# A change to a kernel

A Trainium2 kernel in Tile. Each change is traced through the code before it is run; then its result is given, and at the end why.

## The inputs

From the reference program:

~~~python
D_MODEL = 2048
BATCH = 1
SEQ = 256
DEPTH = 2
D_FOURIER = D_MODEL // 2
FOURIER_GROUPS = 8
FOURIER_GROUP_DIM = D_FOURIER // FOURIER_GROUPS
V_HEAD_DIM = 128
D_ATTN = D_MODEL // 2
N_HEADS = D_ATTN // V_HEAD_DIM
QK_NOPE_DIM = 128
QK_ROPE_DIM = 64
QK_HEAD_DIM = QK_NOPE_DIM + QK_ROPE_DIM
Q_LORA_RANK = D_MODEL // 4
KV_LORA_RANK = D_MODEL // 8
D_MIX = D_FOURIER + D_ATTN
IN_SPLITS = (D_FOURIER, D_FOURIER, Q_LORA_RANK, KV_LORA_RANK, QK_ROPE_DIM, D_ATTN)
D_IN = sum(IN_SPLITS)
ROPE_THETA = 10000.0
Q_BLOCK = 128
NORM_EPS = 1e-6
DEEPNORM_ALPHA = (2 * DEPTH) ** 0.25
DEEPNORM_BETA = (8 * DEPTH) ** -0.25
DEPTH_2 = 1
N_META = 16
POOL_WIDTH = D_MODEL // 2
POOL_WINDOWS = (2, 4, 8, 16)
N_POOL_GROUPS = len(POOL_WINDOWS)
POOL_GROUP_DIM = POOL_WIDTH // N_POOL_GROUPS
CONV_WIDTH = D_MODEL // 2
CONV_KERNEL = 31
D_FF = 4 * D_MODEL
IN_COLS = POOL_WIDTH + 2 * CONV_WIDTH + 2 * D_MODEL
RMS_EPS = 1e-6
LN_EPS = 1e-5
_drawn_inputs = setup_inputs
def setup_inputs(seed=0):
    out = dict(first_inputs(seed))
    for name, value in second_inputs(seed + 1).items():
        if name != "x":
            out[name + "_2"] = value
    return out
def setup_inputs(seed=0):
    import zlib
    import numpy as np
    out = dict(_drawn_inputs(seed))
    spreads = {}
    factors = {'b_ada': 6.314,
     'q_norm': 8.0,
     'w_q_b': 3.469,
     'kv_norm': 8.0,
     'b_dw_2': 3.34,
     'conv_ln_b_2': 6.497}
    for name, (base, spread) in spreads.items():
        noise = np.random.default_rng([zlib.crc32(name.encode()), seed]).standard_normal(out[name].shape)
        drawn = base * np.exp(spread * noise) if base else spread * noise
        out[name] = __import__('jax').numpy.asarray(drawn.astype(out[name].dtype))
    for name, factor in factors.items():
        out[name] = (out[name] * factor).astype(out[name].dtype)
    return out
~~~

## The kernel

This version passes the check below. Parts that the changes do not touch are left out, as marked.

~~~python
import math
from collections import deque
from contextlib import ExitStack
import numpy as np
import concourse.bass as bass
import concourse.tile as tile
from concourse import mybir
from concourse._compat import with_exitstack
F32 = mybir.dt.float32
F32R = mybir.dt.float32r
I32 = mybir.dt.int32
AF = mybir.ActivationFunctionType
# ... lines 13 to 15 left out
D = 2048
T = 256
KT = D // 128
H = 8
NM = 16
TM = T + NM
# ... lines 22 to 33 stand in the diff
C_COLS = 514
class Stream:
    def __init__(self, nc, raw_pool, hl_pool):
        self.nc, self.raw_pool, self.hl_pool = nc, raw_pool, hl_pool
        self.dmas, self.pieces = [], []
        self.n_dma = self.n_split = 0
        self.raw, self.ready = {}, deque()
    def push(self, src, shape, pieces):
        self.dmas.append((src, shape))
        for p in pieces:
            self.pieces.append((len(self.dmas) - 1, p))
    def dma_to(self, n):
# ... lines 46 to 52 stand in the diff
                raw = raw.rearrange("p (a b c) -> p a b c", a=shape[0], b=shape[1])
            if isinstance(src, list):
                for i, part in enumerate(src):
                    self.nc.sync.dma_start(out=raw[:, i], in_=part)
            else:
                self.nc.sync.dma_start(out=raw, in_=src)
            self.raw[self.n_dma] = raw
            self.n_dma += 1
    def split(self):
        i, fn = self.pieces[self.n_split]
        self.dma_to(i + RAW_BUFS)
        got = fn(self.raw[i])
        if got is not None:
            self.ready.append(got)
        self.n_split += 1
    def advance(self, n=LAG):
        while len(self.ready) < n and self.n_split < len(self.pieces):
            self.split()
    def take(self, ahead=True):
        self.advance(1)
        got = self.ready.popleft()
        if ahead:
            self.advance()
        return got
@with_exitstack
def body(ctx: ExitStack, tc: tile.TileContext, a: dict):
    nc = tc.nc
    out = a["out"]
    pool = lambda name, bufs, **kw: ctx.enter_context(tc.tile_pool(name=name, bufs=bufs, **kw))
    const = pool("const", 1)
# ... lines 83 to 89 stand in the diff
    psm = pool("psm", 6, space=PSUM)
    pss = pool("pss", 2, space=PSUM)
    act, dve, pe, gps = nc.scalar, nc.vector, nc.tensor, nc.gpsimd
    def t2(dt=F32R, name="t2"):
        return t2_p.tile([128, 2, TM], dt, name=name, tag="t2")
# ... lines 95 to 101 stand in the diff
        if side:
            return pss.tile([128, 512], F32, name="bs", tag="bs")
        return psm.tile([128, 512], F32, name="bm", tag="bm")
    def flat(t):
        return t.rearrange("p a t -> p (a t)")
    def tt(o, i0, i1, op, eng=None):
        (eng or dve).tensor_tensor(out=o, in0=i0, in1=i1, op=op)
    def stt(o, i0, s, i1, op0, op1, eng=None):
        (eng or dve).scalar_tensor_tensor(out=o, in0=i0, scalar=s, in1=i1, op0=op0, op1=op1)
    def ts(o, i0, s1, op0, s2=None, op1=None, eng=None):
        if op1 is None:
            (eng or dve).tensor_scalar(out=o, in0=i0, scalar1=s1, scalar2=None, op0=op0)
        else:
            (eng or dve).tensor_scalar(out=o, in0=i0, scalar1=s1, scalar2=s2, op0=op0, op1=op1)
    def split(hi, lo, src):
        act.copy(out=hi, in_=src)
        tt(lo, src, hi.bitcast(F32), ALU.subtract)
    def mm(o, l, r, start, stop):
        pe.matmul(o, l, r, start=start, stop=stop)
# ... lines 121 to 126 left out
        new = (lambda dt=F32: sm(w, dt)) if w <= 4 else (lambda dt=F32: t1_p.tile([128, TM], dt, name="t1", tag="t1")[:, :w])
# ... lines 128 to 142 left out
    S = Stream(nc, raw_p, hl_p)
    def hl(n, wide=False):
        if wide:
            return flat(t2(name="hi"))[:, :n], flat(t2(name="lo"))[:, :n]
        return (
            hl_p.tile([128, 768], F32R, name="hi", tag="hi")[:, :n],
            hl_p.tile([128, 768], F32R, name="lo", tag="lo")[:, :n],
        )
    def piece(k, c=slice(None), wide=False):
        def fn(raw):
            src = raw[:, k, c]
            h, l = hl(src.shape[-1], wide)
            split(h, l, src)
            return h, l
        return fn
    def plain(w, k0, nk, c0, n):
# ... lines 159 to 174 stand in the diff
            h, l = hl(768)
            for o, s0, w in ((0, 0, 128), (512, 128, 64)):
                src = raw[:, k].rearrange("p (h e) -> p h e", h=4)[:, :, s0:s0 + w]
                hv = h[:, o:o + 4 * w].rearrange("p (h e) -> p h e", h=4)
                lv = l[:, o:o + 4 * w].rearrange("p (h e) -> p h e", h=4)
                split(hv, lv, src)
            return h, l
# ... lines 182 to 190 stand in the diff
        return got
    W_IN_GROUPS = [
        (2048, [("cq", i) for i in range(4)] + [("ckv", i) for i in range(2)]),
# ... lines 194 to 197 left out
        (2816, [("kr", 0)] + [("z", 8 + i) for i in range(5)]),
        (3520, [("z", 13 + i) for i in range(3)]),
    ]
    def group_cols(g):
        c, tiles = [], 0
        for key in g[1]:
            m = 64 if key[0] == "kr" else 128
            c.append((tiles, m, key))
            tiles += m
        return c, tiles
    cst = const.tile([128, C_COLS], F32, name="cst")
    ident = cst[:, C_ID:C_ID + 128]
    ones = const.tile([128, 128], F32, name="ones")
    vcol = const.tile([128, V_ROWS], F32, name="vcol")
    cact = const.tile([128, KT], F32, name="cact")
# ... lines 213 to 215 left out
    modc = [const.tile([128, 2, KT], F32, name=f"modc{l}") for l in range(2)]
# ... lines 217 to 225 left out
    def gemm_T(tiles, kts, mov, consume, mode="pair", before=None, pump=None):
        banks = {}
        for ki, k in enumerate(kts):
            if before is not None:
                before(k)
            h, l = S.take()
            xm = mov(k)
            first, last = ki == 0, ki == len(kts) - 1
            for i, (c0, m, key) in enumerate(tiles):
                if first:
                    banks[i] = bank()
                b = banks[i]
                wh, wl = h[:, c0:c0 + m], l[:, c0:c0 + m]
                if mode == "pair":
                    mm(b[:m].rearrange("p (a t) -> p a t", a=2), wh, xm[:, :, :T], first, False)
                    mm(b[:m, T:], wl, xm[:, 0, :T], False, last)
                else:
                    n = T if mode == "one" else TM
                    mm3(b[:m, :n], wh, wl, xm[:, 0, :n], xm[:, 1, :n], first, last)
                if last:
                    consume(key, b, m)
            if pump is not None:
                pump()
    def gemm_B(kts, st, consume, before=None, pump=None, tail=0, after_half=None):
        for hf in range(2):
            banks = {}
            def go(ki, nb, h, l, toks):
                xs = st(kts[ki])
                first, last = ki == 0, ki == len(kts) - 1
# ... lines 255 to 279 left out
    class Side:
        def __init__(self):
            self.q = deque()
        def add(self, g):
            self.q.append(g)
        def pump(self, n=1):
            while self.q and n:
                try:
                    next(self.q[0])
                    n -= 1
                except StopIteration:
                    self.q.popleft()
# ... lines 292 to 294 left out
    side = Side()
# ... lines 296 to 317 left out
    def transposes(j):
        b = bank(side=True)
        for kk in range(2):
            kt = 2 * j + kk
            for tk in range(2):
                src = pieces[tk, kt // 4][:, (kt % 4) * 128:(kt % 4 + 1) * 128]
                o = kk * 256 + tk * 128
                pe.transpose(b[:, o:o + 128], src, ident)
        return b
    def ada_reduce_cols(acc, n, dst):
        b = bank(side=True)
        for i in range(n):
            mm(b[:, i:i + 1], acc[:, i * 128:(i + 1) * 128], ones[:, 0:1], True, True)
        dve.tensor_copy(dst, b[:, :n])
    def ada_reduce_rows(acc, dst):
        for i in range(4):
            b = bank(side=True)
# ... lines 335 to 346 stand in the diff
            act.activation(out=raw, in_=raw, func=AF.Identity, scale=w)
            tt(acc, acc, raw, ALU.add, eng=gps)
        else:
            stt(acc, raw, w, acc, ALU.mult, ALU.add)
    class AdaPart:
        def __init__(self, l, part, done):
# ... lines 353 to 369 stand in the diff
        while finished:
            p = finished.popleft()
            p.done(p.acc)
# ... lines 373 to 389 stand in the diff
        else:
            split(view(t[rows, 0, :width]), view(t[rows, 1, :width]), src)
    def prod(l, o, x, xc, y, yc, start, stop):
        if WHOLE[l]:
            mm(o, x[:, 0, xc], y[:, 0, yc], start, stop)
        else:
            mm3(o, x[:, 0, xc], x[:, 1, xc], y[:, 0, yc], y[:, 1, yc], start, stop)
    cs, fold_pending = {}, deque()
    def fourier_blocks(l, g0):
        got = []
        def cs_piece(raw):
# ... lines 401 to 421 left out
    def layer(l, after_x):
# ... lines 423 to 428 left out
        kr = {}
        def ztile(i):
            if i // 2 not in zp:
                zp[i // 2] = t2(F32, name="zz")
            return zp[i // 2][:, i % 2, :T]
# ... lines 434 to 460 left out
        def ctile(i):
            if i // 2 not in cf:
                cf[i // 2] = t2(F32, name="cf")
            return cf[i // 2][:, i % 2, :T]
# ... lines 465 to 543 left out
        def mk_q(key, b, m):
            kind, i = key
# ... lines 546 to 560 left out
        def project(hf, pump=None):
            tiles = [(512 + 128 * j, 128, ("qr", 2 * hf + j)) for j in range(2)]
            tiles += [(128 * i, 128, ("qn", 4 * hf + i)) for i in range(4)]
            gemm_T(tiles, range(4), lambda k: c2[k], mk_q, mode="one", pump=pump)
# ... lines 565 to 647 left out
        def consume(key, full):
            kind, i = key
            if kind == "z":
                mk_z(i, full)
            elif kind == "u":
                mk_u(i, full)
            elif kind == "kr":
                mk_kr(full)
        hT = {}
        def modulate(kt, src):
            f = t1()
            ts(f[:, :T], src, modc[l][:, 1, kt:kt + 1], ALU.mult, modc[l][:, 0, kt:kt + 1], ALU.add)
            hT[kt] = t2(name="hT")
            split(hT[kt][:, 0, :T], hT[kt][:, 1, :T], f[:, :T])
        def group_events(gi, pump):
            if gi == 0:
                side.add(rms_gen())
            if gi == 3:
# ... lines 666 to 746 stand in the diff
        side.add(att_gen(0))
        project(1, pump=lambda: side.pump(2))
        side.add(att_gen(4))
        if l == 1:
            setup_block2()
        def need(k):
            while k not in yT:
                side.pump(1)
                assert side.q or k in yT
        sts = [stats_tile() for _ in range(2)]
        gb = []
# ... lines 758 to 764 stand in the diff
            p = hf * 2 + nb
            c = slice(p * 512, (p + 1) * 512)
            t = flat(t2(F32, name="yt"))[:, :512]
            ada_finish()
            tt(t, b, gate[l][:, c], ALU.mult)
            stt(x[tk][:, c], x[tk][:, c], ALPHA, t, ALU.mult, ALU.add)
            ln_stats(tk, sts[tk], p)
            if p == 3:
                mu, r = ln_finish(sts[tk], 1e-6)
                for p in range(4):
                    c = slice(p * 512, (p + 1) * 512)
# ... lines 776 to 781 left out
        side.drain()
# ... lines 783 to 802 left out
    def scaled_input(vbase, meta):
        hT = {}
        def before(k):
            if k % 2:
                return
            for j in ((0, 1, 2) if k == 0 else (k // 2 + 2,)):
                if j >= 8:
                    continue
                b = transposes(j)
                for kk in range(2):
                    kt = 2 * j + kk
                    f = t1()
                    ts(f[:, :T], b[:, kk * 256:kk * 256 + 256], vc(vbase, kt), ALU.mult)
                    hT[kt] = t2(name="hT")
                    o = NM if meta else 0
                    split(hT[kt][:, 0, o:o + T], hT[kt][:, 1, o:o + T], f[:, :T])
                    if meta:
                        gps.tensor_copy(hT[kt][:, :, :NM], late["metaT"][:, kt])
        return hT, before
    W2_GROUPS = []
    keys = [(n, i) for n, c in (("zp", 8), ("v", 8), ("g", 8), ("ga", 16), ("gb", 16)) for i in range(c)]
    for i in range(0, 56, 6):
        W2_GROUPS.append((i * 128, keys[i:i + 6]))
    OUT_GROUPS = [(0, 6), (6, 6), (12, 4)]
# ... lines 827 to 837 stand in the diff
            while sh < w:
                n = t2(F32, name="sw")
                tt(n[:, :, 2 * sh - 1:TM], s[:, :, 2 * sh - 1:TM], s[:, :, sh - 1:TM - sh], ALU.add)
                s, sh = n, sh * 2
                yield
            f = t2(F32, name="pd")
            stt(f[:, :, :T], s[:, :, NM:TM], 1.0 / w, z[:, :, NM:TM], ALU.mult, ALU.subtract)
            yield
            for i in range(2):
                t = t2(name="dT")
                split(t[:, 0, :T], t[:, 1, :T], f[:, i, :T])
                dT[2 * g + i] = t
            yield
        POOL_CT = (1, 4, 6)
# ... lines 852 to 858 stand in the diff
                        t = t1()
                        act.activation(out=t[:, :T], in_=src, func=AF.Identity, scale=w)
                        tt(cv[:, ct], cv[:, ct], t[:, :T], ALU.add, eng=gps)
                    else:
                        stt(cv[:, ct], src, w, cv[:, ct], ALU.mult, ALU.add)
                if j % 2:
                    yield
            conv_done.append(len(cts))
        conv_done = []
        wdw = late["wdw"]
        def conv_ln_gen():
# ... lines 870 to 893 left out
            for ct in range(8):
# ... lines 895 to 901 left out
                stt(f[:, :T], h[:, :T], 1.0, pre[:, :T], ALU.add, ALU.mult)
                cT[ct] = t2(name="cT")
                split(cT[ct][:, 0, :T], cT[ct][:, 1, :T], f[:, :T])
                yield
        def consume(key, b, m):
            kind, i = key
            if kind == "zp":
                if i % 2 == 0:
                    zt[i // 2] = t2(F32, name="zt")
                act.copy(out=zt[i // 2][:, i % 2, :], in_=b[:, :TM])
# ... lines 912 to 922 stand in the diff
                    conv.add(conv_gen((2, 4, 3)))
                    conv.add(conv_gen((5, 6, 7)))
            else:
                if i not in th:
                    th[i] = t2(F32, name="th")
                f = t1()
                fin_pair(b, m)(f[:, :T])
                act.activation(out=th[i][:, 0 if kind == "ga" else 1, :T], in_=f[:, :T], func=AF.Tanh, scale=0.5)
        conv = Side()
        def pump():
            side.pump()
            conv.pump()
        for gi, g in enumerate(W2_GROUPS):
            tiles, _ = group_cols(g)
            gemm_T(tiles, range(KT), (lambda k: hT[k]) if gi < 4 else (lambda k: hT[k][:, :, NM:]), consume,
                   mode="meta" if gi < 4 else "pair", before=before if gi == 0 else None, pump=pump)
        hT.clear()
        side.drain()
# ... lines 941 to 967 left out
        def cons_b(n, b, m):
            y = half(b)
            mb = t1()
            stt(mb[:, :T], th[n][:, 1, :T], 1.0, y, ALU.add, ALU.mult)
            s = t1()
            tt(s[:, :T], mb[:, :T], th[n][:, 0, :T], ALU.add)
            mT[n] = t2(name="mT")
            split(mT[n][:, 0, :T], mT[n][:, 1, :T], s[:, :T])
            th.pop(n)
        conv.add(conv_ln_gen())
        for i0, n in OUT_GROUPS:
            tiles = [(128 * i, 128, i0 + i) for i in range(n)]
            gemm_T(tiles, range(8), lambda k: yp[k], cons_a, pump=lambda: conv.pump(1))
        conv.drain()
# ... lines 982 to 988 stand in the diff
            c = slice(p * 512, (p + 1) * 512)
            sq_sum(b, ss[tk][:, p:p + 1])
            tt(og[tk][:, c], b, gpost[:, c], ALU.mult)
            if p == 3:
                r = rms_x(tk, ss[tk])
                for p in range(4):
                    c = slice(p * 512, (p + 1) * 512)
                    stt(x[tk][:, c], og[tk][:, c], r, x[tk][:, c], ALU.mult, ALU.add)
                rms_pieces(tk)
# ... lines 998 to 1006 stand in the diff
            def cons_up(n, b, m):
                f = t1()
                fin_pair(b, m)(f[:, :T])
                r = t1()
                stt(r[:, :T], f[:, :T], 0.0, f[:, :T], ALU.max, ALU.mult)
                rT[n] = t2(name="rT")
                split(rT[n][:, 0, :T], rT[n][:, 1, :T], r[:, :T])
            def cons_down(hf, tk, nb, b):
                p = hf * 2 + nb
                c = slice(p * 512, (p + 1) * 512)
                f = acc[tk][:, c]
# ... lines 1018 to 1024 left out
                tt(f, f, gpost[:, c], ALU.mult)
                if p == 3:
                    r = rms_x(tk, ss[tk])
                    for p in range(4):
                        c = slice(p * 512, (p + 1) * 512)
                        o = flat(t2(F32, name="ot"))[:, :512]
                        stt(o, acc[tk][:, c], r, x[tk][:, c], ALU.mult, ALU.add)
                        nc.sync.dma_start(out=out[0, tk * 128:(tk + 1) * 128, c], in_=o)
            for i0, n in OUT_GROUPS:
# ... lines 1034 to 1063 stand in the diff
            while extra and n:
                extra.popleft()()
                n -= 1
        go(lead)
        for i, m in enumerate(main):
            m()
            if i % every == every - 1:
# ... lines 1071 to 1109 stand in the diff
        for gp in range(2):
            src = a["w_pool_grp"][0][2 * gp:2 * gp + 2].rearrange("g (k p) n -> p (g k) n", p=128)
            def fn(i):
                def f(raw):
                    r = raw[:, 2 * i:2 * i + 2].rearrange("p k n -> p (k n)")
                    h, l = hl(512)
                    split(h, l, r)
                    return h, l
                return f
            main.append(lambda src=src: S.push(src, [4, 256], [fn(0), fn(1)]))
# ... lines 1120 to 1123 left out
        for j in range(4):
            for i0, n in OUT_GROUPS:
                main += blocks(a["w_up"][0], 0, KT, j * D + i0 * 128, n * 128)
            main += blocks_B(a["w_down"][0], 16 * j, TAIL if j == 3 else 0)
        for m in main:
            m()
    def setup_early():
        crow = t1()[:KT, :128]
        nc.scalar.dma_start(out=crow, in_=a["c"].rearrange("o (j p) -> (o j) p", p=128))
        nc.scalar.dma_start(out=cst, in_=a["cst"])
# ... lines 1134 to 1145 stand in the diff
        dve.tensor_copy(ct, b[:, :KT])
        th = t1()[:, :KT]
# ... lines 1148 to 1155 stand in the diff
        ts(hcg, vcol[:, V_CG:V_CG + 16], 0.5, ALU.mult)
        pi = t1_p.tile([128, T], I32, name="pi", tag="t1")
        nc.scalar.dma_start(out=pi, in_=a["positions"].to_broadcast([128, T]))
        ang, k, q = t1()[:, :T], t1()[:, :T], t1()[:, :T]
        dve.tensor_copy(ang, pi)
        ts(ang, ang, cst[:, C_FREQ:C_FREQ + 1], ALU.mult)
        ts(k, ang, 1.0 / TWO_PI, ALU.mult, 12582912.0, ALU.add)
        ts(k, k, -12582912.0, ALU.add)
# ... lines 1164 to 1177 left out
    def setup_block2():
# ... lines 1179 to 1181 left out
        for ct in range(8):
            pe.transpose(b[:, ct * 32:ct * 32 + 31], wraw[:31, ct * 128:(ct + 1) * 128], ident[:31, :31])
        wdw = t1()[:, :248].rearrange("p (c j) -> p c j", c=8)
# ... lines 1185 to 1191 left out
        ts(v[:NM], ss[:NM], 1.0 / D, ALU.mult, 1e-6, ALU.add)
        r = sm()
        rsqrt(r, v, NM)
        ts(mraw[:NM, :D], mraw[:NM, :D], r[:NM], ALU.mult)
        b = bank(side=True)
        for kt in range(KT):
            pe.transpose(b[:, kt * NM:(kt + 1) * NM], mraw[:NM, kt * 128:(kt + 1) * 128], ident[:NM, :NM])
        g = t1()
        tt(g[:, :T].rearrange("p (k m) -> p k m", k=KT), b[:, :T].rearrange("p (k m) -> p k m", k=KT),
           vcol[:, V_GMIX:V_GMIX + KT].unsqueeze(2).to_broadcast([128, KT, NM]), ALU.mult)
# ... lines 1202 to 1208 stand in the diff
    layer(1, rms_pieces)
    block2()
    mlp()
    assert S.n_split == len(S.pieces) and not S.ready
_IN = ["x", "c", "positions", "w_ada", "b_ada", "w_in", "q_norm", "w_q_b", "kv_norm", "w_kv_b", "w_fmix", "w_out",
       "ln_g", "ln_b"]
_IN2 = ["meta", "g_pre_mix", "w_in", "w_pool_grp", "pool_scale", "w_pool_out", "w_dw", "b_dw", "conv_ln_g",
        "conv_ln_b", "w_conv_out", "w_o", "g_post_mix", "g_pre_mlp", "w_up", "w_down", "g_post_mlp"]
# ... lines 1217 to 1250 left out
~~~

## The check

Each version is built for the chip and then run in the instruction-level simulator with its race detector on. The run must end, and the outputs must be finite and agree with the reference within bounds. A version can fail by a data race, a semaphore race, a deadlock, NaN or inf, wrong values, a read of memory that it has not written, or a refusal by the build. The simulator fills memory that was never written with NaN and refuses most reads of bytes that still belong to an earlier tile. Tile gives a tile its slot at its first write; tiles of one tag take their slots in the order in which the code first writes them, while other ready work may be reordered; a deadlock over slots is found when the kernel is built. The race detector takes semaphore waits and drains, with what follows from them, as order. Queue order serves between TensorE's matmuls and transposes, except in the row-tile case below; on another engine it does not order a compute instruction's write after an earlier compute instruction's read, whatever the distance. It also counts as data races, when nothing orders them, two engines on one PSUM bank and 32-partition quadrant, reads included; two matmuls from different row tiles of one tiling mode into one bank and quadrant; and two Pool instructions in which different Q7 cores both read or both write the same 16 partitions, the cores being counted from each operand's start partition. A wait on an engine's compute instruction covers its earlier compute instructions. Most reads of SBUF or PSUM bytes last written under another tensor's name are refused, padding included.

## Change 1, to the kernel above

~~~diff
--- before.py
+++ after.py
@@ -22,12 +22,19 @@
 QK_SCALE = 1.0 / math.sqrt(192)
 ALPHA = 4.0 ** 0.25
 TWO_PI = 2.0 * math.pi
-LAG = 2
+LAG = 3
+RAW = 2048
 RAW_BUFS = 5
 TAIL = 4
 WHOLE = (True, True)
-GATE0 = 9
-ADA_MERGE = (0, 2, 1)
+K_BLOCKS = (((0, 4), (4, 4), (8, 4), (12, 4)), ((0, 4), (4, 4), (8, 4), (12, 4)))
+GATE0 = 0
+LATE = 0
+EARLY = 8
+ADA_MERGE = (8, 1, 1)
+GATE_MERGE = (0, 1, 1)
+MOD_MERGE = (0, 1, 1)
+GATE1 = 0
 V_QN, V_KVN, V_PS, V_BDW, V_CG, V_CB, V_GMIX, V_GMLP = 0, 8, 12, 20, 28, 36, 44, 60
 V_ROWS = 76
 C_ID, C_ROT, C_DUP, C_DUPS, C_FREQ, C_SGN = 0, 128, 256, 384, 512, 513
@@ -46,7 +53,7 @@
         while self.n_dma < min(n, len(self.dmas)):
             src, shape = self.dmas[self.n_dma]
             size = int(np.prod(shape))
-            raw = self.raw_pool.tile([128, 2048], F32, name="raw", tag="raw")[:, :size]
+            raw = self.raw_pool.tile([128, RAW], F32, name="raw", tag="raw")[:, :size]
             if len(shape) == 2:
                 raw = raw.rearrange("p (a b) -> p a b", a=shape[0])
             elif len(shape) == 3:
@@ -83,7 +90,7 @@
     raw_p = pool("raw", RAW_BUFS)
     hl_p = pool("hl", LAG + 1)
     x_p = pool("x", 1)
-    t2_p = pool("t2", 39)
+    t2_p = pool("t2", 33)
     t1_p = pool("t1", 7)
     b8_p = pool("b8", 4)
     sm_p = pool("sm", 4)
@@ -95,7 +102,7 @@
     def t1():
         return t1_p.tile([128, TM], F32, name="t1", tag="t1")
     def b8():
-        return b8_p.tile([128, 8 * (TM + 14)], F32, name="b8", tag="b8")
+        return b8_p.tile([128, D], F32, name="b8", tag="b8")
     def sm(w=1, dt=F32):
         return sm_p.tile([128, 4], dt, name="sm", tag="sm", bufs=20)[:, :w]
     def bank(side=False):
@@ -159,16 +166,17 @@
         src = w[k0 * 128:(k0 + nk) * 128, c0:c0 + n].rearrange("(k p) n -> p k n", p=128)
         S.push(src, [nk, n], [piece(k) for k in range(nk)])
     def blocks(w, k0, k1, c0, n):
-        nk = min(4, 2048 // n, k1 - k0)
-        return [lambda k=k: plain(w, k, nk, c0, n) for k in range(k0, k1, nk)]
+        nk = min(4, RAW // n, k1 - k0)
+        return [lambda k=k: plain(w, k, min(nk, k1 - k), c0, n) for k in range(k0, k1, nk)]
     def blocks_B(w, k0, tail=0):
         got = []
         for hf in range(2):
-            for k in range(0, KT, 2):
-                src = w[(k0 + k) * 128:(k0 + k + 2) * 128, hf * 1024:(hf + 1) * 1024].rearrange("(k p) n -> p k n", p=128)
+            nk = RAW // 1024
+            for k in range(0, KT, nk):
+                src = w[(k0 + k) * 128:(k0 + k + nk) * 128, hf * 1024:(hf + 1) * 1024].rearrange("(k p) n -> p k n", p=128)
                 pcs = [piece(kk, slice(nb * 512, nb * 512 + 512), hf == 1 and k + kk >= KT - tail)
-                       for kk in range(2) for nb in range(2)]
-                got.append(lambda src=src, pcs=pcs: S.push(src, [2, 1024], pcs))
+                       for kk in range(nk) for nb in range(2)]
+                got.append(lambda src=src, pcs=pcs: S.push(src, [nk, 1024], pcs))
         return got
     def wq_piece(k):
         def fn(raw):
@@ -182,9 +190,10 @@
         return fn
     def proj_blocks(l, hf):
         got = []
-        for k in (0, 2):
-            src = a["w_q_b"][l][k * 128:(k + 2) * 128, hf * 768:(hf + 1) * 768].rearrange("(k p) n -> p k n", p=128)
-            got.append(lambda src=src: S.push(src, [2, 768], [wq_piece(0), wq_piece(1)]))
+        nk = RAW // 768
+        for k in range(0, 4, nk):
+            src = a["w_q_b"][l][k * 128:(k + nk) * 128, hf * 768:(hf + 1) * 768].rearrange("(k p) n -> p k n", p=128)
+            got.append(lambda src=src: S.push(src, [nk, 768], [wq_piece(i) for i in range(nk)]))
         for q in (0, 1):
             src = a["w_kv_b"][l][:, hf * 1024 + q * 512:hf * 1024 + (q + 1) * 512].rearrange("(k p) n -> p k n", p=128)
             got.append(lambda src=src: S.push(src, [2, 512], [piece(0), piece(1)]))
@@ -335,12 +344,13 @@
             mm(b, ones, acc[:, i * 512:(i + 1) * 512], True, True)
             act.copy(out=dst[:, i * 512:(i + 1) * 512], in_=b)
     def acc_tile(l, part):
-        acc = b8()[:, :D]
+        acc = b8()
         gps.memset(acc, 0.0)
         gps.dma_start(out=acc[0:1, :], in_=a["b_ada"][l:l + 1, part * D:(part + 1) * D])
         return acc
-    ADA0_DVE = 320
-    ADA_DVE = 1152
+    ADA_PE = ((2, 0), (0, 0))
+    ADA_SHARE = (0.625, 0.5625)
+    ADA_DVE = 0.5625
     def ada_add(acc, raw, kt, on_pool):
         w = cact[:, kt:kt + 1]
         if on_pool:
@@ -353,17 +363,20 @@
             self.l, self.part, self.done, self.acc = l, part, done, None
         def blocks(self):
             got = []
+            n = min(RAW, D)
             for kt in range(KT):
-                src = a["w_ada"][self.l][kt * 128:(kt + 1) * 128, self.part * D:(self.part + 1) * D]
-                def fn(raw, kt=kt):
-                    if kt == 0:
-                        ada_finish()
-                        self.acc = acc_tile(self.l, self.part)
-                    for c, on_pool in ((slice(0, ADA_DVE), False), (slice(ADA_DVE, D), True)):
-                        ada_add(self.acc[:, c], raw[:, c], kt, on_pool)
-                    if kt == KT - 1:
-                        finished.append(self)
-                got.append(lambda src=src, fn=fn: S.push(src, [D], [fn]))
+                for c0 in range(0, D, n):
+                    src = a["w_ada"][self.l][kt * 128:(kt + 1) * 128, self.part * D + c0:self.part * D + c0 + n]
+                    def fn(raw, kt=kt, c0=c0):
+                        if kt == 0 and c0 == 0:
+                            ada_finish()
+                            self.acc = acc_tile(self.l, self.part)
+                        cut = int(ADA_DVE * n)
+                        for lo, hi, on_pool in ((0, cut, False), (cut, n, True)):
+                            ada_add(self.acc[:, c0 + lo:c0 + hi], raw[:, lo:hi], kt, on_pool)
+                        if kt == KT - 1 and c0 + n == D:
+                            finished.append(self)
+                    got.append(lambda src=src, fn=fn: S.push(src, [n], [fn]))
             return got
     finished = deque()
     def ada_finish():
@@ -373,17 +386,80 @@
     gate = {}
     def gate_done(l):
         def fn(acc):
-            gate[l] = b8()[:, :D]
+            gate[l] = b8()
             ada_reduce_rows(acc, gate[l])
         return fn
-    def mod_done(l, part):
-        def fn(acc):
-            ada_reduce_cols(acc, KT, modc[l][:, part, :])
-            if part == 1:
-                ts(modc[l][:, 1, :], modc[l][:, 1, :], 1.0, ALU.add)
-        return fn
+    class AdaMod:
+        def __init__(self, l, k0, nk):
+            self.l, self.k0, self.nk, self.acc = l, k0, nk, None
+        def start(self):
+            ada_finish()
+            n = self.nk * 128
+            self.acc = b8()[:, :2 * n].rearrange("p (a n) -> p a n", a=2)
+            self.n_pe = ADA_PE[self.l][self.k0 > 0]
+            m = self.n_pe
+            self.rows = [(slice(p, p + q), bank(side=self.k0 > 0)) for p, q in (((0, 2),) if m <= 2 else ((0, 1), (1, 1)))] if m else []
+            gps.memset(self.acc, 0.0)
+            for part in range(2):
+                c = part * D + self.k0 * 128
+                gps.dma_start(out=self.acc[0:1, part, :], in_=a["b_ada"][self.l:self.l + 1, c:c + n])
+        def done(self, acc):
+            nk, m = self.nk, self.n_pe
+            got = {}
+            for ps, b in self.rows:
+                for p in range(ps.start, ps.stop):
+                    for c in range(0, m, 2):
+                        w = min(2, m - c) * 128
+                        r = t1()
+                        o = (p - ps.start) * m * 128 + c * 128
+                        act.copy(out=r[0:1, :w], in_=b[0:1, o:o + w])
+                        for i in range(w // 128):
+                            got[p * nk + c + i] = r[0:1, i * 128:i * 128 + 128]
+            b = bank(side=True)
+            for i in range(2 * nk):
+                mm(b[:, i:i + 1], acc[:, i // nk, (i % nk) * 128:(i % nk + 1) * 128], ones[:, 0:1], True, i not in got)
+                if i in got:
+                    mm(b[:, i:i + 1], got[i], ones[0:1, 0:1], False, True)
+            o = modc[self.l][:, :, self.k0:self.k0 + nk]
+            dve.tensor_copy(o[:, 0], b[:, 0:nk])
+            ts(o[:, 1], b[:, nk:2 * nk], 1.0, ALU.add)
+            mod_ready.append((self.l, self.k0, nk))
+        def blocks(self):
+            wv = a["w_ada"][self.l].rearrange("k (s n) -> k s n", s=3)
+            n = self.nk * 128
+            most = RAW // (2 * n)
+            got = []
+            for k in range(0, KT, most):
+                rows = min(most, KT - k)
+                def fn(raw, k=k, rows=rows):
+                    if k == 0:
+                        self.start()
+                    m = self.n_pe
+                    for ps, b in self.rows:
+                        w = (ps.stop - ps.start) * m * 128
+                        for kk in range(rows):
+                            mm(b[0:1, :w].rearrange("o (a n) -> o a n", n=m * 128), cact[:, k + kk:k + kk + 1],
+                               raw[:, kk, ps, :m * 128], k + kk == 0, k + kk == KT - 1)
+                    cut = m * 128 + int(ADA_SHARE[self.l] * (n - m * 128)) // 32 * 32
+                    for kk in range(rows):
+                        for c, on_pool in ((slice(m * 128, cut), False), (slice(cut, n), True)):
+                            if c.start == c.stop:
+                                continue
+                            ada_add(self.acc[:, :, c], raw[:, kk, :, c], k + kk, on_pool)
+                    if k + rows == KT:
+                        finished.append(self)
+                src = [wv[kk * 128:(kk + 1) * 128, 0:2, self.k0 * 128:self.k0 * 128 + n] for kk in range(k, k + rows)]
+                got.append(lambda src=src, fn=fn: S.push(src, [rows, 2, n], [fn]))
+            return got
+    mod_ready = deque()
+    half_used = {}
     def operand(l, name):
-        return t2(F32 if WHOLE[l] else F32R, name=name)
+        if not WHOLE[l]:
+            return t2(name=name)
+        if (l, name) in half_used:
+            return half_used.pop((l, name))[:, 1:2]
+        half_used[l, name] = t = t2(F32, name=name)
+        return t[:, 0:1]
     def store(l, t, src, width=T, rows=slice(None), view=lambda v: v):
         if WHOLE[l]:
             act.copy(out=view(t[rows, 0, :width]), in_=src)
@@ -666,81 +742,76 @@
                 side.add(four_gen(0))
             if gi == 4:
                 side.add(four_gen(4))
-        def pump():
-            ada_finish()
-            side.pump()
+        full = {}
+        def acc_view(key):
+            kind, i = key
+            if kind in ("cq", "ckv"):
+                return ctile(i + (4 if kind == "ckv" else 0))
+            if kind == "z":
+                return ztile(i)
+            if key not in full:
+                if kind == "kr":
+                    full[key] = t2(F32, name="krf")[:64, 0, :T]
+                else:
+                    if ("up", i // 2) not in full:
+                        full["up", i // 2] = t2(F32, name="uf")
+                    full[key] = full["up", i // 2][:, i % 2, :T]
+            return full[key]
+        xT = {}
         if l == 0:
             for tk in range(2):
                 norm_x(tk)
-            xT = {}
+            while S.n_split < EARLY:
+                S.split()
             for j in range(8):
                 b = transposes(j)
                 xT[j] = t2(F32, name="xT")
                 act.copy(out=flat(xT[j])[:, :512], in_=b)
-            setup_late(vrow)
-            full = {}
-            def acc_view(key):
-                kind, i = key
-                if kind in ("cq", "ckv"):
-                    return ctile(i + (4 if kind == "ckv" else 0))
-                if kind == "z":
-                    return ztile(i)
-                if key not in full:
-                    if kind == "kr":
-                        full[key] = t2(F32, name="krf")[:64, 0, :T]
-                    else:
-                        if ("up", i // 2) not in full:
-                            full["up", i // 2] = t2(F32, name="uf")
-                        full[key] = full["up", i // 2][:, i % 2, :T]
-                return full[key]
-            for blk in range(4):
-                acc = ada0[blk]
-                S.advance()
-                b = bank(side=True)
-                for i in range(8):
-                    mm(b[:, i:i + 1], acc()[:, i // 4, (i % 4) * 128:(i % 4 + 1) * 128], ones[:, 0:1], True, True)
-                k0 = blk * 4
-                dve.tensor_copy(modc[0][:, 0, k0:k0 + 4], b[:, 0:4])
-                ts(modc[0][:, 1, k0:k0 + 4], b[:, 4:8], 1.0, ALU.add)
-                for kt in range(k0, k0 + 4):
-                    modulate(kt, flat(xT[kt // 2])[:, (kt % 2) * 256:(kt % 2) * 256 + 256])
-                def cons(key, b, m):
-                    o = acc_view(key)
-                    if blk == 0:
-                        act.copy(out=o, in_=b[:m, :T])
-                    else:
-                        tt(o, b[:m, :T], o, ALU.add)
-                    if blk == 3:
-                        consume(key, o)
-                for gi, g in enumerate(W_IN_GROUPS):
-                    tiles, _ = group_cols(g)
-                    gemm_T(tiles, range(k0, k0 + 4), lambda k: hT[k], cons, mode="one", pump=pump)
-                    if blk == 3:
-                        group_events(gi, pump)
-        else:
-            def before(k):
-                if k % 2 == 0:
-                    for j in ((0, 1, 2) if k == 0 else (k // 2 + 2,)):
-                        if j < 8:
-                            b = transposes(j)
-                            for kk in range(2):
-                                modulate(2 * j + kk, b[:, kk * 256:kk * 256 + 256])
+        def mod_gen(k0, nk):
+            for kt in range(k0, k0 + nk):
+                j = kt // 2
+                if l == 0:
+                    src = flat(xT[j])
+                else:
+                    if kt % 2 == 0:
+                        b = transposes(j)
+                    src = b
+                modulate(kt, src[:, (kt % 2) * 256:(kt % 2) * 256 + 256])
+                if kt % 2 or l == 0:
+                    yield
+        def mods():
+            ada_finish()
+            while mod_ready and mod_ready[0][0] == l:
+                side.add(mod_gen(*mod_ready.popleft()[1:]))
+        def mods_until(k):
+            while k not in hT:
+                mods()
+                assert side.q
+                side.pump()
+        def pump(n=1):
+            mods()
+            side.pump(n)
+        last_blk = len(K_BLOCKS[l]) - 1
+        for blk, (k0, nk) in enumerate(K_BLOCKS[l]):
+            S.advance()
+            if l == 0 and blk == LATE:
+                setup_late()
             def cons(key, b, m):
-                kind, i = key
-                if kind in ("cq", "ckv"):
-                    o = ctile(i + (4 if kind == "ckv" else 0))
+                o = acc_view(key)
+                if blk == 0:
                     act.copy(out=o, in_=b[:m, :T])
-                elif kind == "kr":
-                    f = t1()
-                    act.copy(out=f[:m, :T], in_=b[:m, :T])
-                    consume(key, f[:m, :T])
                 else:
-                    consume(key, b[:m, :T])
+                    tt(o, b[:m, :T], o, ALU.add)
+                if blk == last_blk:
+                    consume(key, o)
             for gi, g in enumerate(W_IN_GROUPS):
                 tiles, _ = group_cols(g)
-                gemm_T(tiles, range(KT), lambda k: hT[k], cons, mode="one", before=before if gi == 0 else None, pump=pump)
-                group_events(gi, pump)
-        hT.clear()
+                gemm_T(tiles, range(k0, k0 + nk), lambda k: hT[k], cons, mode="one",
+                       before=(lambda k: mods_until(min(k + 3, k0 + nk - 1))) if gi == 0 else None, pump=lambda: pump(-(-4 // nk) if blk == last_blk else 1))
+                if blk == last_blk:
+                    group_events(gi, pump)
+            for k in range(k0, k0 + nk):
+                hT.pop(k)
         while 5 not in c2:
             side.pump()
         project(0, pump=pump)
@@ -758,7 +829,7 @@
         def load_gb(hf):
             if hf == 0:
                 for name in ("ln_g", "ln_b"):
-                    t = b8()[:, :D]
+                    t = b8()
                     gps.dma_start(out=t, in_=a[name][l:l + 1, :].to_broadcast([128, D]))
                     gb.append(t)
         def cons_out(hf, tk, nb, b):
@@ -827,11 +898,13 @@
     def block2():
         hT, before = scaled_input(V_GMIX, True)
         zt, dT, vt, th, yp, cT = {}, {}, {}, {}, {}, {}
-        gpost = b8()[:, :D]
+        gpost = b8()
         gps.dma_start(out=gpost, in_=a["g_post_mix"][0:1, :].to_broadcast([128, D]))
-        apad = b8().rearrange("p (c t) -> p c t", c=8)
-        gps.memset(apad[:, :, 0:14], 0.0)
-        cv = b8()[:, :D].rearrange("p (c t) -> p c t", c=8)
+        halves = [b8()[:, :4 * (TM + 14)].rearrange("p (c t) -> p c t", c=4) for _ in range(2)]
+        for t in halves:
+            gps.memset(t[:, :, 0:14], 0.0)
+        apad = [halves[i // 4][:, i % 4] for i in range(8)]
+        cv = b8().rearrange("p (c t) -> p c t", c=8)
         def pool_gen(g):
             z = zt[g]
             w, s, sh = 2 << g, z, 1
@@ -852,7 +925,7 @@
         def conv_gen(cts):
             for j in range(31):
                 for ct in cts:
-                    src, w = apad[:, ct, j:j + T], wdw[:, ct, j:j + 1]
+                    src, w = apad[ct][:, j:j + T], wdw[:, ct, j:j + 1]
                     if j == 0:
                         ts(cv[:, ct], src, w, ALU.mult, vc(V_BDW, ct), ALU.add)
                     elif ct in POOL_CT:
@@ -912,11 +985,11 @@
                 if i % 2:
                     side.add(pool_gen(i // 2))
             elif kind == "v":
-                act.copy(out=apad[:, i, 14:14 + TM], in_=b[:, :TM])
+                act.copy(out=apad[i][:, 14:14 + TM], in_=b[:, :TM])
             elif kind == "g":
                 t = t1()
                 act.activation(out=t, in_=b[:, :TM], func=AF.Tanh, scale=0.5)
-                stt(apad[:, i, 14:14 + TM], t, 1.0, apad[:, i, 14:14 + TM], ALU.add, ALU.mult)
+                stt(apad[i][:, 14:14 + TM], t, 1.0, apad[i][:, 14:14 + TM], ALU.add, ALU.mult)
                 if i == 1:
                     conv.add(conv_gen((0, 1)))
                 elif i == 7:
@@ -982,7 +1055,7 @@
         for i0, n in OUT_GROUPS:
             tiles = [(128 * i, 128, i0 + i) for i in range(n)]
             gemm_T(tiles, range(8), lambda k: cT[k], cons_b)
-        og = [b8()[:, :D] for _ in range(2)]
+        og = [b8() for _ in range(2)]
         ss = [sm(4) for _ in range(2)]
         def cons_o(hf, tk, nb, b):
             p = hf * 2 + nb
@@ -998,9 +1071,9 @@
         gemm_B(list(range(16)), lambda k: mT[k], cons_o, tail=TAIL)
     def mlp():
         hT, before = scaled_input(V_GMLP, False)
-        gpost = b8()[:, :D]
+        gpost = b8()
         gps.dma_start(out=gpost, in_=a["g_post_mlp"][0:1, :].to_broadcast([128, D]))
-        acc = [b8()[:, :D] for _ in range(2)]
+        acc = [b8() for _ in range(2)]
         ss = [sm(4) for _ in range(2)]
         for j in range(4):
             rT = {}
@@ -1034,30 +1107,6 @@
                 tiles = [(128 * i, 128, i0 + i) for i in range(n)]
                 gemm_T(tiles, range(KT), lambda k: hT[k], cons_up, before=before if j == 0 and i0 == 0 else None)
             gemm_B(list(range(16)), lambda k: rT[k], cons_down, tail=TAIL if j == 3 else 0)
-    ada0 = {}
-    def ada_block0(blk):
-        holder = {}
-        def get():
-            if not holder:
-                t = b8()[:, :1024].rearrange("p (a n) -> p a n", a=2)
-                gps.memset(t, 0.0)
-                for part in range(2):
-                    c = part * D + blk * 512
-                    gps.dma_start(out=t[0:1, part, :], in_=a["b_ada"][0:1, c:c + 512])
-                holder[0] = t
-            return holder[0]
-        ada0[blk] = get
-        wv = a["w_ada"][0].rearrange("k (s n) -> k s n", s=3)
-        got = []
-        for k in range(0, KT, 2):
-            def fn(raw, k=k):
-                acc = get()
-                for kk in range(2):
-                    for c, on_pool in ((slice(0, ADA0_DVE), False), (slice(ADA0_DVE, 512), True)):
-                        ada_add(acc[:, :, c], raw[:, kk, :, c], k + kk, on_pool)
-            src = [wv[kk * 128:(kk + 1) * 128, 0:2, blk * 512:(blk + 1) * 512] for kk in (k, k + 1)]
-            got.append(lambda src=src, fn=fn: S.push(src, [2, 2, 512], [fn]))
-        return got
     def merge(main, extra, lead, per, every):
         extra = deque(extra)
         def go(n):
@@ -1071,39 +1120,27 @@
                 go(per)
         go(-1)
     def plan():
-        gate0 = AdaPart(0, 2, gate_done(0)).blocks()
-        ada = [ada_block0(blk) for blk in range(4)]
-        for b in ada[0]:
+        gates = [AdaPart(l, 2, gate_done(l)).blocks() for l in range(2)]
+        mod = [[AdaMod(l, k0, nk).blocks() for k0, nk in K_BLOCKS[l]] for l in range(2)]
+        for b in mod[0][0]:
             b()
-        for blk in range(4):
-            main = []
-            for gi, g in enumerate(W_IN_GROUPS):
-                if blk == 3 and gi in (3, 4):
-                    main += fourier_blocks(0, 4 * (gi - 3))
-                main += blocks(a["w_in"][0], 4 * blk, 4 * blk + 4, g[0], group_cols(g)[1])
-            if blk == 3:
-                merge(main, gate0[:GATE0], 0, 1, 1)
+        for l in range(2):
+            n = (GATE0, GATE1)[l]
+            for blk, (k0, nk) in enumerate(K_BLOCKS[l]):
+                last = blk + 1 == len(K_BLOCKS[l])
+                main = []
+                for gi, g in enumerate(W_IN_GROUPS):
+                    if last and gi in (3, 4):
+                        main += fourier_blocks(l, 4 * (gi - 3))
+                    main += blocks(a["w_in"][l], k0, k0 + nk, g[0], group_cols(g)[1])
+                merge(main, gates[l][:n] if last else mod[l][blk + 1], *MOD_MERGE)
+            main = proj_blocks(l, 0) + proj_blocks(l, 1)
+            main += blocks_B(a["w_out"][l], 0, TAIL)
+            extra = gates[l][n:]
+            if l == 0:
+                merge(main, extra + mod[1][0], *ADA_MERGE)
             else:
-                merge(main, ada[blk + 1], 0, 1, 1)
-        for l in range(2):
-            main = []
-            extra = []
-            if l == 1:
-                for gi, g in enumerate(W_IN_GROUPS):
-                    if gi in (3, 4):
-                        main += fourier_blocks(1, 4 * (gi - 3))
-                    main += blocks(a["w_in"][1], 0, KT, g[0], group_cols(g)[1])
-                extra = AdaPart(1, 2, gate_done(1)).blocks()
-            main += proj_blocks(l, 0) + proj_blocks(l, 1)
-            main += blocks_B(a["w_out"][l], 0, TAIL)
-            if l == 0:
-                extra = gate0[GATE0:]
-                for part in range(2):
-                    extra += AdaPart(1, part, mod_done(1, part)).blocks()
-            if l == 0:
-                merge(main, extra, *ADA_MERGE)
-            else:
-                merge(main, extra, 0, 1, 1)
+                merge(main, extra, *GATE_MERGE)
         main = []
         for gi, g in enumerate(W2_GROUPS):
             main += blocks(a["w_in_2"][0], 0, KT, g[0], group_cols(g)[1])
@@ -1134,12 +1171,6 @@
         for tk in range(2):
             nc.sync.dma_start(out=x[tk], in_=a["x"][0, tk * 128:(tk + 1) * 128, :])
         gps.memset(ones, 1.0)
-        vrow = t1()[:V_ROWS, :128]
-        r = 0
-        for name in ("q_norm", "kv_norm", "pool_scale", "b_dw", "conv_ln_g", "conv_ln_b", "g_pre_mix", "g_pre_mlp"):
-            v = a[name].rearrange("l (j p) -> (l j) p", p=128)
-            nc.scalar.dma_start(out=vrow[r:r + v.shape[0], :], in_=v)
-            r += v.shape[0]
         b = bank(side=True)
         pe.transpose(b[:, :KT], crow, ident[:KT, :KT])
         ct = t1()[:, :KT]
@@ -1148,8 +1179,13 @@
         act.activation(out=th, in_=ct, func=AF.Tanh, scale=0.5)
         stt(cact, th, 1.0, ct, ALU.add, ALU.mult)
         ts(cact, cact, 0.5, ALU.mult)
-        return vrow
-    def setup_late(vrow):
+    def setup_late():
+        vrow = t1()[:V_ROWS, :128]
+        r = 0
+        for name in ("q_norm", "kv_norm", "pool_scale", "b_dw", "conv_ln_g", "conv_ln_b", "g_pre_mix", "g_pre_mlp"):
+            v = a[name].rearrange("l (j p) -> (l j) p", p=128)
+            nc.scalar.dma_start(out=vrow[r:r + v.shape[0], :], in_=v)
+            r += v.shape[0]
         b = bank(side=True)
         pe.transpose(b[:, :V_ROWS], vrow, ident[:V_ROWS, :V_ROWS])
         dve.tensor_copy(vcol, b[:, :V_ROWS])
@@ -1202,7 +1238,7 @@
         metaT = flat(t2(name="meta"))[:, :KT * 2 * NM].rearrange("p (k a m) -> p k a m", k=KT, a=2)
         split(metaT[:, :, 0], metaT[:, :, 1], g[:, :T].rearrange("p (k m) -> p k m", k=KT))
         late["wdw"], late["metaT"] = wdw, metaT
-    vrow = setup_early()
+    setup_early()
     plan()
     S.dma_to(RAW_BUFS)
     layer(0, norm_x)
~~~

### Trace

1. Hunks in order.
- Constants: `LAG` 2→3, so `hl_p` has 4 slots per tag; K blocks and merge tuples are added.
- `Stream.dma_to`: 2048 becomes `RAW`, the same number.
- Pools: `t2` 39→33; the `b8` tile shrinks from 2288 to 2048 floats.
- `blocks`, `blocks_B`, `proj_blocks`: written through `RAW`, with nk 2 for each of the last two.
- Ada: `AdaPart` cut points change; the new `AdaMod` uses a `b8` accumulator, `bank`, `t1` rows and `modc`; `operand` now hands out halves of a t2.
- `layer`: both layers run four K blocks, with `mod_gen` feeding `hT`.
- `block2`: `apad` becomes two b8 halves. `mlp`: only the `[:, :D]` slices on `b8()` are dropped.
- `plan`: new order of pushes. `setup_late` now loads `vrow` itself.

2. Space. t2 falls by 6 × 2176 = 13056 B, and b8 by 4 × 960 = 3840 B. `hi` and `lo` grow by 2 × 3072 = 6144 B. The sum falls, so space is no concern.

3. Does `RAW` still hold each push? AdaMod has nk 4, n 512 and most = 2048 // 1024 = 2, giving shape [2, 2, 512] = 2048. proj is 2 × 768 = 1536 and blocks_B is 2 × 1024. For w_in groups 768 wide, nk = 2. All fit.

4. Is `modc` ready before each block? Layer 0 block 0: `EARLY = 8` splits the 8 AdaMod pieces, the last of which appends to `finished`. `mods_until` calls `mods()`, which calls `ada_finish()`, and `done` fills `mod_ready`. For k = 0, target min(3, 3) = 3 pumps `mod_gen(0, 4)` through kt = 3. For a middle block the merge puts its 8 pushes among the first 8 pushes of the block before, so they are split before that block ends. For layer 1, block 0's mod follows gate 0 in the merge: 24 extras, lead 8, then one after each main block, ending at main index 15 of 24. That closes in time.

5. Gate 1 has 16 pushes, one after each of main indices 0 to 15. Index 15 is the last half-0 block of w_out. Is the gate reduced before `cons_out` of half 0? Taking piece (15, nb 0) leaves (15, nb 1) ready, and `advance` to 3 must pass the gate piece to reach half 1. `cons_out` then calls `ada_finish()` before `gate[l]`. How `gemm_B` calls `take` is left out; with the default `ahead` it holds.

6. `ADA_PE` row 0 is (2, 0). For block 0, m = 2: the one entry is (slice(0, 2), bank), and the matmul writes b[0:1, :512], one full bank, with start at k = 0 only. `done` copies 256 columns per part into two t1 rows. Then `mm(b[:, i], acc..., True, i not in got)` is followed by the one-row matmul with start False in the same column, so each column's group closes before the next starts. Columns already finished keep their data, because a start clears bits, not data (the Trainium skill's PSUM page). Columns 0:256 of acc still hold the memset and the bias row, so the sum is complete.

7. b8 in block2: gpost, two halves and cv are 4 tiles for 4 slots. The two `og` tiles come after the conv work, when the halves and cv are finished. The half width 4 × 286 = 1144 fits 2048, and columns 14 + 272 = 286 fit. This closes.

8. t2 in `mlp`: hT 16 + rT 16 = 32, and one `ot`. At j = 3 the 16 wide tiles replace hT. 33 is enough there. In `cons_o`, mT 16 plus 16 wide tiles is 32.

9. t2 in block2's W2 groups. hT has 16 tiles, read by every group up to gi = 9. `dT[2 * g + i] = t` makes 8. The pool generators need (g + 3) yields each, 18 in all, so with one pump per k step they are written out around gi = 1 to 2, before any `th`. The pool weights are pushed after the whole W2 loop (`for gp in range(2)`), so dT lives past gi = 9. `th[i] = t2(F32, name="th")` makes 16 for ga, keys 24 to 39, in gi = 4 to 6. The demand is 16 + 8 + 16 = 40.

10. That exceeds even the passing 39, so how did 39 run? With 39, th[0..14] fit and th[15] waits. Its bank is already copied by `fin_pair(b, m)(f[:, :T])` into an f of tag t1, so the bank is free. Only the Tanh waits, holding one f of 7. Later gb keys use the six other t1 slots and write th tiles that exist; the matmuls reach gi = 9, hT[0] is released and th[15] gets its slot. The shortage is paid in t1 slots.

11. Now with 33: 33 − 24 = 9, so th[0..8] fit and th[9..15] wait. That is 7 Tanh instructions, each with its f unreadable by anyone else and unreleased. `t1_p = pool("t1", 7)` has exactly 7 slots, all of them then held. Can something else free one? zt and the sw and pd temporaries are already finished and not counted; metaT is read only while hT is made. conv's own t1 tiles add demand, not slots.

12. Follow the next key. gb 0 (key 40, gi = 6) needs `f = t1()`: no slot, since its first write comes after the seven f's in code order. gb 0 and gb 1 keep their banks. gi = 7 wants six banks of tag `bm`; psm has 6 and two are held, so the fifth tile's first matmul waits. gi = 9 is never reached, so no hT is released. dT waits for pool weights, whose `hi`/`lo` tiles come after the W2 pieces in the same 4-slot tags. The cycle is closed: th[9] waits for hT or dT, these for PE, PE for a bank, the bank for a t1, and the t1 for th[9].

13. Could reordering help? Tiles of one tag are first written in code order, so gb 0's f cannot precede the f of th[15], nor a pool weight the W2 weights. Nothing in the printed lines breaks the cycle; what `fin_pair` does inside is left out, but any scratch it takes only adds demand.

14. Remaining places. `apad[i]` as a list of half views keeps the zero columns: the memsets cover 0:14 of both halves, and 14:286 are written by the v keys. `operand` halves: `t[:, 0:1]` and `t[:, 1:2]` are each read at index 0 under WHOLE. `setup_late` has its own `vrow`, with all 76 rows loaded before the transpose. No earlier fault appears.

15. Weighing: the ada rework closes in every place that could be read. The cut of t2 to 33 meets a demand of 40 and leaves seven waiting Tanh inputs for seven t1 slots. It does not depend on timing, and a slot cycle is found when the kernel is built. The forecast is a deadlock over the t2 and t1 slots in block2.

Verdict before the run: it deadlocks (chance of passing: 10 in 100).

### Result

The version deadlocked.

~~~text
DeadlockException: Deadlock detected!
Tile th_12592 (needed by I-12597, InstActivation from kernel.py::1003) is waiting for a slot of tag 't2' of pool 't2' (bufs=33); all of that tag's slots are held by dT_10405, dT_10408, dT_10509, dT_10512, dT_10637, dT_10640, dT_10896, dT_10899, hT_10003, hT_10009, hT_10066, hT_10072, hT_10129, hT_10135, hT_10192, hT_10198, hT_9837, hT_9843, hT_9854, hT_9860, hT_9871, hT_9877, hT_9940, hT_9946, th_12109, th_12117, th_12125, th_12133, th_12141, th_12149, th_12568, th_12576, th_12584.
Tile hi_12950 (needed by I-12952, InstTensorCopy from kernel.py::124) is waiting for a slot of tag 'hi' (without tag= or offset=, a tile's tag is its name) of pool 'hl' (bufs=4); all of that tag's slots are held by hi_12842, hi_12858, hi_12876, hi_12926.
Tile t1_12907 (needed by I-12910, InstTensorTensor from kernel.py::115) is waiting for a slot of tag 't1' (without tag= or offset=, a tile's tag is its name) of pool 't1' (bufs=7); all of that tag's slots are held by t1_12593, t1_12601, t1_12609, t1_12883, t1_12891, t1_12899, t1_12908.
Tile bm_12939 (needed by I-12940, InstMatmult from kernel.py::127) is waiting for a slot of tag 'bm' (without tag= or offset=, a tile's tag is its name) of pool 'psm' (bufs=6); all of that tag's slots are held by bm_12627, bm_12630, bm_12633, bm_12930, bm_12933, bm_12936.
Tile raw_12982 (needed by I-12983, InstDMACopy from kernel.py::65) is waiting for a slot of tag 'raw' (without tag= or offset=, a tile's tag is its name) of pool 'raw' (bufs=5); all of that tag's slots are held by raw_12772, raw_12806, raw_12840, raw_12874, raw_12948.
If the tiles on a line above must be live at the same time, raise bufs= for their tag or give some of them another tag.
  line 1283, in kernel: with tile.TileContext(nc) as tc:
~~~

## Trying a fix

Steps 9 to 12 found it. The 33 `t2` slots are dT 8, hT 16 and th 9. th_12592 is ga 9; six t1 tiles (12593 to 12609, 12883 to 12899) wait for Tanh, t1_12908 is likely `fin_pair` scratch, and bm_12939 starves. `pool("t2", 33)` is the fault; 37 fits the freed space.

~~~diff
--- before.py
+++ after.py
@@ -91,5 +91,5 @@
     hl_p = pool("hl", LAG + 1)
     x_p = pool("x", 1)
-    t2_p = pool("t2", 33)
+    t2_p = pool("t2", 37)
     t1_p = pool("t1", 7)
     b8_p = pool("b8", 4)
~~~

With 37, th[0] to th[12] fit. The f tiles of ga 13 to 15 and later gb 13 hold four t1 slots, leaving three for the other gb keys, so gi = 9 is reached and hT[0] frees a slot. Four tiles add 8704 B against the 10752 B saved, so the total stays below the passing kernel's. The risk is a value fault or race in the new `AdaMod` code, which the build never let run, or more t1 scratch than the message suggests. Chance of passing: 75 in 100.

The patched version passed the check.

The run confirms that 37 slots build, fit and agree with the reference; the patched version was not run on a chip. The patch cures the cycle and gives up four of the six `t2` slots that the change had cut. Demand is still 40, so ga 13 to 15 and gb 13 wait, now within `t1`. The scratch in `fin_pair` stays a reading of a left-out line, and neither 37 as the least count nor the space total was tested alone.

## Why change 1 failed

The rule, from the code and the message: until gi = 9 frees hT[0], each Tanh whose th has no slot holds its f in `t1`, first for the ga keys and then for the gb keys of the same th tiles, and while a group that wants all six banks is still to come, the next f with its likely scratch must fit beside those held, or its key keeps its bank and that group starves. At 33 slots ga 9 to 14 hold six, so ga 15 makes it 6 + 2 against 7. The kernel before the change was short too, but its 39 slots held back a single th, 1 + 2 of 7, and that protected these lines. At 37 it is 3 + 2 up to gb 13, whose f then becomes the fourth one held, and gb 13 is the last key of gi = 8.

On a chip. The build stops while the instructions are being ordered, so no program exists and nothing reaches a chip.

The trace in hindsight. Steps 9 to 12 decided it: 40 against 33, then waiting Tanh inputs filling t1. Step 11, "7 Tanh instructions, each with its f", and step 15, "seven waiting Tanh inputs": six f's are held, and the seventh slot holds `t1_12908`. Step 12, "gb 0 (key 40, gi = 6) needs `f = t1()`: no slot": the stop comes one key earlier, at th[15]'s f, `t1_12907`. Step 12, "psm has 6 and two are held, so the fifth tile's first matmul waits": three are held and the fourth tile waits. Step 1, "`AdaPart` cut points change": the cut is only written differently, since int(0.5625 × 2048) is the old 1152. Step 13's doubt about `fin_pair` is settled only as likely: scratch there tightened the cycle. Step 5 rested on left-out `gemm_B` lines; the patched version passed with those lines unchanged.

To carry over. When a pool's slot count is cut, count the tiles live together at its fullest loop; if the new count is short of that, count how many input tiles of the waiting instructions the next pool must hold, scratch included.
